# A change to a kernel

A Trainium2 kernel in raw Bass. Each change is traced through the code before it is run; then its result is given, and at the end why.

## The inputs

From the reference program:

~~~python
D_MODEL = 1024
BATCH = 1
SEQ = 512
DEPTH = 2
DEC_BATCH = 8
DEC_SEQ = 8
PAST_LEN = 4096
PAGE_SIZE = 128
EPS = 1e-6
NEG_BIG = -1e30
D_PLE = 256
GROUP_WIDTH = D_MODEL // 4
A_HEADS = 4
A_DK = GROUP_WIDTH // A_HEADS
A_DV = GROUP_WIDTH // A_HEADS
A_WIDTH = A_HEADS * A_DV
A_CHUNK = 16
B_HEADS = 4
B_DK = GROUP_WIDTH // B_HEADS
B_DV = GROUP_WIDTH // B_HEADS
B_WIDTH = B_HEADS * B_DV
B_QKV = 2 * B_HEADS * B_DK + B_WIDTH
B_CONV = 4
B_CHUNK = 64
C_WIDTH = GROUP_WIDTH
C_CONV = 31
D_GROUPS = 4
D_WIDTH = GROUP_WIDTH
D_GC = D_WIDTH // D_GROUPS
POOL_WINDOWS = (2, 4, 8, 16)
POOL_BUF = 15
MIX_WIDTH = A_WIDTH + B_WIDTH + C_WIDTH + D_WIDTH
IN_SIZES = (A_HEADS * A_DK, A_HEADS * A_DK, A_WIDTH, A_WIDTH, B_QKV, B_WIDTH, B_HEADS, B_HEADS, 2 * C_WIDTH, D_WIDTH)
IN_COLS = 2 * A_HEADS * A_DK + 2 * A_WIDTH + B_QKV + B_WIDTH + 2 * B_HEADS + 2 * C_WIDTH + D_WIDTH
PEER_HEADS = 8
PEER_NKEYS = 128
PEER_N = PEER_NKEYS * PEER_NKEYS
PEER_DKEY = 128
PEER_TOPK = 16
~~~

The reference program's inputs, by name, type and shape:

~~~text
x_prompt: float32 [1, 512, 1024]
x_sample: float32 [8, 8, 1024]
state_hgrn: float32 [2, 8, 4, 64, 64]
state_gdn: float32 [2, 8, 4, 64, 64]
state_gdn_conv: float32 [2, 8, 3, 768]
state_conf_conv: float32 [2, 8, 30, 256]
state_pool: float32 [2, 8, 15, 256]
p_prompt: float32 [2, 1, 512, 256]
p_sample: float32 [2, 8, 8, 256]
norm_mix: float32 [2, 1024]
w_in: float32 [2, 1024, 2824]
hgrn_lb_logits: float32 [2, 256]
hgrn_norm: float32 [2, 256]
gdn_conv_w: float32 [2, 4, 768]
gdn_a_log: float32 [2, 4]
gdn_dt_bias: float32 [2, 4]
gdn_norm: float32 [2, 64]
conf_dw_w: float32 [2, 31, 256]
conf_dw_b: float32 [2, 256]
conf_ln_g: float32 [2, 256]
conf_ln_b: float32 [2, 256]
pool_w: float32 [2, 4, 64, 64]
pool_scale: float32 [2, 256]
w_out: float32 [2, 1024, 1024]
norm_ffn: float32 [2, 1024]
peer_wq: float32 [2, 1024, 1024]
peer_keys: float32 [2, 8, 2, 128, 64]
peer_u: float32 [2, 16384, 1024]
peer_v: float32 [2, 16384, 1024]
norm_ple: float32 [2, 1024]
ple_gate_w: float32 [2, 1024, 1024]
ple_proj_w: float32 [2, 256, 1024]
norm_final: float32 [1024]
~~~

## The kernel

This version passes the check below. Parts that the changes do not touch are left out, as marked.

~~~python
from contextlib import ExitStack
import numpy as np
import concourse.bass as bass
from concourse import mybir
F32 = mybir.dt.float32
F32R = mybir.dt.float32r
U32 = mybir.dt.uint32
ALU = mybir.AluOpType
ACT = mybir.ActivationFunctionType
AX = mybir.AxisListType.X
D = 1024
KT = D // 128
DEPTH = 2
SEQ = 512
NB = 8
# ... lines 16 to 21 left out
ROWS = [128, 128, 128, 128, SAM]
COL = [0, 128, 256, 384, 512]
# ... lines 24 to 36 left out
NKEYS = 128
# ... lines 38 to 48 left out
HALF = TOK // 2
# ... lines 50 to 67 left out
SLOTS = 128
GSLOTS = 128
ALL_SLOTS = SLOTS + GSLOTS
LEAD = 24
CHUNK = 16
# ... lines 73 to 79 stand in the diff
MIXW = KT * TOK + 3 * D + KT * (256 + 8) + KT * D + 2 * TOK + 6 * (SEQ + 3 + 8 * 11) + NT * 264 + TMPW
UNION = 16784
RING = 3
LEVELS = {False: 7, True: 3}
FM = ["ca0", "cb0", "ca1", "cb1", "p0", "p1", "f0", "f1", "q0", "q1",
      "k0", "k1", "k2", "k3", "k4", "k5", "ga0", "ga1", "gb0", "gb1"]
FM_FIRST = 10
NFM = len(FM)
TMW = 256 + 8
NWF = 3
# ... lines 90 to 118 left out
    at, parts, n = {}, [], 0
    for name, a in put.items():
        a = np.asarray(a, np.float32)
        at[name] = (n, a.shape[1])
# ... lines 123 to 138 left out
class Engine:
    def __init__(self, eng, name, counts):
        self.eng, self.name, self.counts, self.waited = eng, name, counts, {}
    def wait_ge(self, sem, value):
        if value > self.waited.get(id(sem), 0):
            self.waited[id(sem)] = value
            self.eng.wait_ge(sem, value)
    def did(self, ins, *label):
        self.counts.up(self.name, 1, label)
    def sent(self, name, ins, *label):
        self.counts.up(name, 16, label)
def trunk(nc, din, dout, gates_dram, gelus_dram, known):
# ... lines 151 to 156 left out
    def sem(name):
        if name not in sems:
            sems[name] = ctx.enter_context(nc.semaphore(name))
        return sems[name]
    def at(*label):
        return 1 if known is None else known["marks"][label][1]
# ... lines 163 to 166 left out
    CAT, _ = constants()
# ... lines 168 to 199 left out
    XT = region(KT, TOK)
# ... lines 201 to 218 left out
    WF = region(NWF, D)
    WT = region(KT, TMW)
# ... lines 221 to 290 left out
    part = ExitStack()
# ... lines 292 to 344 left out
    WG = region(KT, D)
# ... lines 346 to 382 left out
    XL = region(KT, TOK)
    memory(phase, "mixed_gap", WFbase)
    memory(phase, "w_parts", NWF * D + KT * TMW, F32R)
    WFL = region(NWF, D)
    WTL = region(KT, TMW)
# ... lines 388 to 393 left out
    WTH = region(KT, TMW)
# ... lines 395 to 401 left out
    XH = region(KT, TOK)
    phase.close()
    def wf_high_at(j):
        if j >= FM_FIRST + 2:
            return HIGH_WT[:, j % 2]
        return HIGH_EL if j % 2 == 0 else HIGH_LA if j < 4 else HIGH_GA
# ... lines 408 to 423 left out
    def small(i, c0, w=4, R=None):
# ... lines 425 to 443 left out
    pe_done, act_done, dve_done, pool_done = sem("pe_done"), sem("act_done"), sem("dve_done"), sem("pool_done")
# ... lines 445 to 451 left out
    d_v = [sem(f"v_loaded{i}") for i in range(NVB)]
    d_ge = [sem(f"gelu_loaded{i}") for i in range(NVB)]
# ... lines 454 to 459 stand in the diff
    d_weight = [sem(f"weights_gathered{c}") for c in range(GSLOTS // CHUNK)]
    PAIR_RAW = [UA[:, 2:4], UD, US, RAW_U[:, :, 1]]
    PAIR_PARTS = [(PARTS_A[:, 0:2], PARTS_A[:, 2:4]), (HIGH_N, PARTS_D), (HIGH_C, LOW_S), (UR[:, :, 0], UR[:, :, 1])]
    LATE_RAW = [XN[:, 1], US[:, 0], US[:, 1]]
    LATE_PARTS = [(PARTS_D[:, 0], PARTS_D[:, 1]), (UR[:, 0, 0], UR[:, 0, 1]), (UR[:, 1, 0], UR[:, 1, 1])]
    def u_place(n):
        if n < NKEYS:
            slot = n // 2 % 4
            high, low = PAIR_PARTS[slot]
            return PAIR_RAW[slot][:, n % 2], high[:, n % 2], low[:, n % 2]
# ... lines 470 to 475 left out
        s, each = q % 3, len(range(q % 3, NL, 3))
# ... lines 477 to 497 left out
    def rows_of_step(g):
        return rows_of_unit(g) if g < UNITS else [TAIL[g - UNITS]]
    SLOT_AT = [0, 0, 0]
    for g in range(3, STEPS):
        SLOT_AT.append(SLOT_AT[-1] + (8 if len(rows_of_step(g)) == 2 else 5 if g < UNITS else 3 if g < STEPS - 2 else 0))
    def slots_of_step(g):
# ... lines 504 to 510 stand in the diff
    def halves(t, l, T):
        return t[:, 0:T].rearrange("p (n g w) -> p n g w", g=2, w=1 << l)
# ... lines 513 to 545 left out
    def _(eng):
        sp = Engine(eng, "sp_done", counts)
        def load_params(L):
            sp.sent("params_loaded", eng.dma_start(PAR, din["params"][L]).then_inc(sem("params_loaded"), 16), "params", L)
        for i in range(NT - 1):
            sp.sent(f"h{i}_loaded", eng.dma_start(H[:, i, :], din["x_prompt"][COL[i]:COL[i] + 128, :]).then_inc(sem(f"h{i}_loaded"), 16), "x", i)
            if i == 0:
                load_params(0)
                sp.sent("const_loaded", eng.dma_start(CONST, din["consts"]).then_inc(sem("const_loaded"), 16), "consts")
        sp.sent("h4_loaded", eng.dma_start(H[0:SAM, SAMPLE, :], din["x_sample"]).then_inc(sem("h4_loaded"), 16), "x", SAMPLE)
        def load_wf(L, j):
            sp.sent(f"wf{j % NWF}_loaded", eng.dma_start(WF[:, j % NWF, :], din["w_fm"][L, j]).then_inc(sem(f"wf{j % NWF}_loaded"), 16), "wf", L, j)
        def first_weights(L):
# ... lines 559 to 563 left out
            sp.sent("wt_loaded", eng.dma_start(WT, din["w_tm"][L]).then_inc(sem("wt_loaded"), 16), "wt", L)
            load_wf(L, 2)
        for L in range(DEPTH):
# ... lines 567 to 594 left out
                sp.sent(f"wf{j % NWF}_loaded", eng.dma_start(WF[:, j % NWF, :], din["w_fm"][L, j]).then_inc(sem(f"wf{j % NWF}_loaded"), 16), "wf", L, j)
# ... lines 596 to 614 left out
            for hh in range(2):
                r = slice(64 * hh, 64 * hh + 64)
                sp.sent("gs_p_stored", eng.dma_start(dout["gdn_p"][L, r], GSP[r, 0, :, r]).then_inc(sem("gs_p_stored"), 16), *(("gs_out", L) if hh else ()))
            sp.wait_ge(pe_done, at("filled", "go", L, SAMPLE - 1))
            for j in range(KT):
                if j >= NWF:
                    sp.wait_ge(dve_done, at("wq_low", L, j - NWF))
                sp.sent(f"wf{j % NWF}_loaded", eng.dma_start(WQ[:, j % NWF, :], din["peer_wq"][L, j]).then_inc(sem(f"wf{j % NWF}_loaded"), 16), "wqload", L, j)
                if j == 0:
                    sp.sent("keys_loaded", eng.dma_start(KEYS, din["peer_keys"][L]).then_inc(sem("keys_loaded"), 16), "keys", L)
            def load_u(n):
# ... lines 626 to 645 left out
                eng.dma_start(u_place(n)[0], din["peer_ut"][L, row]).then_inc(u_loaded(L, n)[0], 16)
# ... lines 647 to 658 left out
            for j in range(NKEYS):
# ... lines 660 to 663 left out
                eng.dma_start(VS[:, s, :], din["peer_v"][L, j]).then_inc(d_v[s], 16)
# ... lines 665 to 674 left out
                d = DENSE_ROWS.index(j)
                sp.wait_ge(d_gelu[d % 2], 16 * (NKEYS // 2 * L + d // 2 + 1))
                eng.dma_start(GE[:, s, :], dense_dram[j, :, 0:PW3]).then_inc(d_ge[s], 16)
# ... lines 678 to 688 stand in the diff
                sp.sent("gf_loaded", eng.dma_start(GF, din["norm_final"]).then_inc(sem("gf_loaded"), 16), "gf")
        for i in range(NT):
            sp.wait_ge(dve_done, at("y", i))
            dst = dout["y_prompt"][COL[i]:COL[i] + 128, :] if i < SAMPLE else dout["y_sample"]
            sp.sent(f"y{i % 2}_stored", eng.dma_start(dst, XN[0:ROWS[i], i % 2, :]).then_inc(sem(f"y{i % 2}_stored"), 16), "y_out", i)
# ... lines 694 to 696 left out
    def _(eng):
        pe = Engine(eng, "pe_done", counts)
        mm = eng.matmul
        PARTS = ((0, 0), (1, 0), (0, 1))
# ... lines 701 to 703 left out
        def turn(u, i):
            R = ROWS[i]
            pe.wait_ge(dve_done, at("xn", u, i))
            if u == 0 and i == 0:
                pe.wait_ge(sem("const_loaded"), at("consts"))
            for half in range(2):
                pe.wait_ge(*bank_free())
                b = fill("xt", u, i, half).rearrange("p (k r) -> p k r", k=4)
                for k in range(4):
                    ins = eng.transpose(b[:, k, 0:R], XN[0:R, i % 2, (4 * half + k) * 128:(4 * half + k + 1) * 128],
# ... lines 714 to 730 stand in the diff
        def feature_tile(L, j):
            feature_half(L, j, "p")
# ... lines 733 to 744 left out
        for L in range(DEPTH):
            if L == 0:
                for i in range(NT - 1):
                    turn(0, i)
            feature_half(L, 0, "p")
            feature_half(L, 1, "p")
            turn(3 * L, NT - 1)
            feature_half(L, 0, "s")
# ... lines 753 to 759 stand in the diff
                b = fill("zt", L, i)
                for k in range(KT):
                    for n, (wp, xp) in enumerate(PARTS):
                        ins = mm(b[0:R, 0:TMW], (XH, XL)[xp][:, k, COL[i]:COL[i] + R], (WTH, WTL)[wp][:, k, :],
                                 start=(k == 0 and n == 0), stop=(k == KT - 1 and n == 2))
                pe.did(ins.then_inc(pe_done, 1), "filled", "zt", L, i)
            def over_channels(what, src):
                for part, c0, c1 in (("p", 0, SEQ), ("s", SEQ, TOK)):
# ... lines 768 to 770 left out
                    for c in range(2):
                        ins = mm(b[:, 0:c1 - c0], ones, src[:, c, c0:c1], start=(c == 0), stop=(c == 1))
                    pe.did(ins.then_inc(pe_done, 1), "filled", what, L, part)
            def pool_out():
                pe.wait_ge(dve_done, at("pdiff", L))
                poolw = par("poolw").rearrange("p (c d) -> p c d", c=2)
                for c in range(2):
                    for part, c0, c1 in (("p", 0, SEQ), ("s", SEQ, TOK)):
# ... lines 779 to 784 left out
            def pair_scores(u):
# ... lines 786 to 790 left out
                else:
                    pe.wait_ge(pool_done, at("k_low", L, u))
# ... lines 793 to 795 left out
                    for i in range(SAMPLE):
                        cols = slice(COL[i], COL[i] + 128)
# ... lines 798 to 805 left out
                for two in range(2):
                    pe.wait_ge(*bank_free())
                    b = fill("hsc", L, u, two).rearrange("p (i h t) -> p i h t", i=2, h=2)
                    for n in range(2):
                        cols = slice(COL[2 * two + n], COL[2 * two + n] + 128)
# ... lines 811 to 844 left out
            def head_sums(i):
                R = ROWS[i]
                cols = slice(COL[i], COL[i] + R)
# ... lines 848 to 1166 left out
            def query_half(j, part):
                c0, c1 = (0, HALF) if part == "p" else (HALF, TOK)
# ... lines 1169 to 1297 left out
            for j in range(NKEYS):
# ... lines 1299 to 1301 left out
                for k in range(KT):
                    for m, (a, b) in enumerate(PARTS):
# ... lines 1304 to 1319 left out
            turn(3 * L + 2, GATHER)
            down_turned(0)
            for k in range(KT):
# ... lines 1323 to 1338 stand in the diff
                    ins = mm(b[0:R, :], PT[:, k, cols], WP[:, k, hs], start=(k == 0), stop=(k == 1))
                pe.did(ins.then_inc(pe_done, 1), "filled", "pp", L, i, half)
            ple_half(0, 0)
            down_turned(1)
            turn(3 * L + 2, 1)
            ple_half(0, 1)
            turn(3 * L + 2, 2)
            down_turned(2)
# ... lines 1347 to 1361 stand in the diff
            ple_half(SAMPLE, 1)
            if L + 1 < DEPTH:
                turn(3 * L + 3, 3)
    @block.scalar
    def _(eng):
        act = Engine(eng, "act_done", counts)
        A = eng.activation
        def rms(u, i):
# ... lines 1370 to 1380 left out
            act.did(A(SS[0:R, 5 + i:6 + i], SS[0:R, i:i + 1], ACT.Sqrt, scale=1.0 / D, bias=const("eps")[0:R]).then_inc(act_done, 1), "rms", u, i)
# ... lines 1382 to 1385 left out
        def head_squares(L, i):
# ... lines 1387 to 1390 left out
            act.did(A(HO[:, i, :, 0:R], b[:, 0:2, 0:R], ACT.Copy).then_inc(act_done, 1))
            act.did(A(HSQ[:, i, :, 0:R], b[:, 0:2, 0:R], ACT.Square).then_inc(act_done, 1), "drained", "ho", L, i)
            counts.same(("h_sq", L, i), ("drained", "ho", L, i))
        def head_roots(L, i):
# ... lines 1395 to 1399 left out
            act.did(A(HRT[:, :, 0:R], b[:, 0:2, 0:R], ACT.Sqrt, scale=1.0 / 64, bias=const("eps")).then_inc(act_done, 1), "drained", "h_ms", L, i)
        def take(L, j):
# ... lines 1402 to 1406 left out
            for part in "ps":
# ... lines 1408 to 1414 left out
                elif kind == "p":
                    for dst, piece, _, last in padded_parts(part, PX, c, PW, POOLB, PWS, b):
                        act.did(A(dst, piece, ACT.Copy).then_inc(act_done, 1), *(("drained",) + label if last else ()))
                elif kind == "k":
                    for dst, piece, _, last in padded_parts(part, QR, c, QW, BCONV - 1, QWS, b):
                        act.did(A(dst, piece, ACT.Copy).then_inc(act_done, 1), *(("drained",) + label if last else ()))
                elif kind == "f":
                    act.did(A(pick(LF), src, ACT.Sigmoid).then_inc(act_done, 1))
                    act.did(A(pick(KF), src, ACT.Sigmoid, scale=-1.0).then_inc(act_done, 1), "drained", *label)
# ... lines 1424 to 1429 left out
        def x_high(L, i):
            cols = slice(COL[i], COL[i] + ROWS[i])
            act.wait_ge(dve_done, at("drained", "xt", 3 * L, i, 1))
            act.did(A(XH[:, :, cols], XT[:, :, cols], ACT.Copy).then_inc(act_done, 1), "x_high", L, i)
        def wf_high(L, j):
            if j >= NFM:
                return
            if j >= 2:
# ... lines 1438 to 1443 stand in the diff
                for i in range(3):
                    rms(0, i)
                x_high(0, 0)
                rms(0, 3)
                wf_high(0, 0)
                x_high(0, 1)
                rms(0, SAMPLE)
                x_high(0, 2)
                wf_high(0, 1)
                x_high(0, 3)
            x_high(L, SAMPLE)
# ... lines 1455 to 1457 left out
            for j in range(FM_FIRST):
                take(L, j)
                wf_high(L, j + 2)
# ... lines 1461 to 1466 stand in the diff
                b = bank("zt", L, i)
                act.did(A(VT[0:R, i, :], b[0:R, 0:256], ACT.Copy).then_inc(act_done, 1))
                act.did(A(BA[0:R, i, :], b[0:R, 256:264], ACT.Copy).then_inc(act_done, 1), "drained", "zt", L, i)
# ... lines 1470 to 1476 left out
            wf_high(L, FM_FIRST + 2)
            act.wait_ge(dve_done, at("cyc", L))
            act.did(A(CQ[:, :, :], CY[:, :, :], ACT.Square).then_inc(act_done, 1), "cvar_in", L)
            for c in range(2):
                for part, c0, c1 in (("p", 0, SEQ), ("s", SEQ, TOK)):
                    act.wait_ge(pe_done, at("filled", "py", L, c, part))
                    b = bank("py", L, c, part)
                    act.did(A(MIXT[:, 6 + c, c0:c1], b[:, 0:c1 - c0], ACT.Copy, scale=par("pscale")[:, c:c + 1]).then_inc(act_done, 1), "drained", "py", L, c, part)
# ... lines 1485 to 1491 left out
            for part, c0, c1 in (("p", 0, SEQ), ("s", SEQ, TOK)):
                act.wait_ge(pe_done, at("filled", "cvar", L, part))
                b = bank("cvar", L, part)
                act.did(A(CQ[:, 0, c0:c1], b[:, 0:c1 - c0], ACT.Sqrt, scale=1.0 / 256, bias=const("eps")).then_inc(act_done, 1), "drained", "cvar", L, part)
# ... lines 1496 to 1502 left out
            act.wait_ge(pool_done, at("q_zero", L))
            for c in range(2):
                for hh in range(2):
                    r = slice(64 * hh, 64 * hh + 64)
                    act.did(A(QP[r, c, hh, :], ZQ[r, c, :], ACT.Copy).then_inc(act_done, 1), *(("q_plain", L, c) if hh else ()))
            def unit_exp(u):
# ... lines 1509 to 1511 left out
                act.did(A(v[:, :, 0, :], v[:, :, 0, :], ACT.Exp, scale=-1.0).then_inc(act_done, 1))
                act.did(A(v[:, :, 1, :], v[:, :, 1, :], ACT.Exp).then_inc(act_done, 1), "e", L, u)
            def turned_out(i):
# ... lines 1515 to 1519 left out
                act.did(A(KDT[0:R, i % 2, :], b[0:R, 0:256], ACT.Copy).then_inc(act_done, 1), "drained", "kdt", L, i)
# ... lines 1521 to 1644 left out
            def xr_high(i):
                cols = slice(COL[i], COL[i] + ROWS[i])
                act.wait_ge(dve_done, at("drained", "xt", 3 * L + 1, i, 1))
                act.did(A(XR[:, 0, :, cols], XT[:, :, cols], ACT.Copy).then_inc(act_done, 1), "xr_high", L, i)
            def queries(j, part):
                c0, c1 = (0, HALF) if part == "p" else (HALF, TOK)
# ... lines 1651 to 1653 left out
            def high_u(n):
# ... lines 1655 to 1663 left out
                raw, high, _ = u_place(n)
# ... lines 1665 to 1737 left out
            for pos, i in enumerate(TILES):
# ... lines 1739 to 1745 left out
                if i in SPREAD:
                    act.wait_ge(pe_done, at("filled", "it", L, i))
                    b = bank("it", L, i).rearrange("p (c r) -> p c r", c=4)
                    act.did(A(IT[:, :, COL[i] - DENSE0:COL[i] - DENSE0 + ACROSS[i]], b[:, 0:3, 0:ACROSS[i]], ACT.Copy).then_inc(act_done, 1), "drained", "it", L, i)
# ... lines 1750 to 1759 left out
            for u in range(UNITS):
# ... lines 1761 to 1763 left out
                for q in range(2):
                    act.wait_ge(scattered, 2 * (UNITS * L + u) + q + 1)
                    c = 8 * m + 4 * q
                    A(GBUF[:, b % 2, :, c:c + 4], PS[:, 4 + (u % 2) * 2 + q, :].rearrange("p (t i) -> p i t", t=4),
                      ACT.Copy).then_inc(gates_copied, 1)
                for q in rows_of_unit(u):
                    later_row(q)
            def v_row(j):
# ... lines 1772 to 1775 left out
                A(VR[:, s, 0, :], VS[:, s, :], ACT.Copy).then_inc(v_hi, 1)
                act.wait_ge(gated, n + 1)
                A(HR[:, s, 0, :], GE[:, s, :], ACT.Copy).then_inc(h_hi, 1)
# ... lines 1779 to 1788 left out
            def sigmoid(i, half):
                R = ROWS[i]
                act.wait_ge(pe_done, at("filled", "pg", L, i, half))
                b = bank("pg", L, i, half)
                if i >= 2:
                    act.wait_ge(dve_done, at("drained", "pp", L, i - 2, half))
                act.did(A(SG[0:R, i % 2, half * 512:(half + 1) * 512], b[0:R, :], ACT.Sigmoid).then_inc(act_done, 1), "drained", "pg", L, i, half)
# ... lines 1796 to 1798 left out
            rms(3 * L + 2, 1)
            sigmoid(0, 0)
# ... lines 1801 to 1815 stand in the diff
            sigmoid(3, 1)
            rms(3 * L + 3, 3)
            if L + 1 < DEPTH:
                x_high(L + 1, 1)
                wf_high(L + 1, 1)
            sigmoid(SAMPLE, 0)
            if L + 1 < DEPTH:
                x_high(L + 1, 2)
            sigmoid(SAMPLE, 1)
            rms(3 * L + 3, SAMPLE)
            if L + 1 < DEPTH:
                x_high(L + 1, 3)
    @block.gpsimd
# ... lines 1829 to 1850 stand in the diff
                pool.did(eng.memset(PX[:, c, 0:POOLB], 0.0).then_inc(pool_done, 1))
            for c in range(6):
                pool.did(eng.memset(QR[:, c, 0:BCONV - 1], 0.0).then_inc(pool_done, 1))
            pool.wait_ge(pool_done, count("pool_done"))
            pool.did(eng.memset(BA[64:128, SAMPLE, :], 0.0).then_inc(pool_done, 1), "halos", L)
            pool.wait_ge(sem("const_loaded"), at("consts"))
            pool.wait_ge(pool_done, at("halos", L))
# ... lines 1858 to 1865 stand in the diff
            pool.wait_ge(sem("pool_stored"), at("pool_out", L, 1))
            pool.did(eng.memset(QP, 0.0).then_inc(pool_done, 1), "q_zero", L)
            pool.did(eng.memset(KLOW, 0.0).then_inc(pool_done, 1))
            pool.wait_ge(pool_done, count("pool_done"))
            for u in range(2, HUNITS):
                l, c, T = unit_of(u)
                if u % 2 == 0 and FM_FIRST + 3 + u // 2 < NFM:
                    wf_low(L, FM_FIRST + 3 + u // 2)
# ... lines 1874 to 1878 left out
                pool.did(eng.tensor_tensor(halves(KLOW[:, c], l, T)[:, :, 0, :], halves(KF[:, c], l, T)[:, :, 0, :],
                                           halves(EE[:, u % 2], l, T)[:, :, 0, :], ALU.mult).then_inc(pool_done, 1), "k_low", L, u)
            pool.wait_ge(pe_done, at("w_in", L))
            for c in range(2):
                pool.wait_ge(act_done, at("xc", L, c))
                pool.did(eng.tensor_tensor(SQX[:, c, :], XC[:, c, :], XC[:, c, :], ALU.mult).then_inc(pool_done, 1), "sqx", L, c)
            pool.wait_ge(act_done, at("vt", L))
            pool.wait_ge(pe_done, at("filled", "hsc", L, HUNITS - 1, 0))
            for h in range(4):
                pool.did(eng.tensor_tensor(VM[0:SAM, h], bc(VT[0:SAM, SAMPLE, h * 64:(h + 1) * 64], 1, NB),
                                           bc(member_s[0:SAM], 2, 64), ALU.mult).then_inc(pool_done, 1), *(("vm", L) if h == 3 else ()))
            pool.wait_ge(dve_done, at("loga", L))
            pool.wait_ge(dve_done, at("logrows", L))
            def log_rows(i):
# ... lines 1893 to 1895 left out
                pool.did(eng.tensor_tensor(LB[0:R, i % 2, :, 0:R], bc(ones[0:R, 0:R], 1, 4), bc(small(i, LOGA), 2, R),
                                           ALU.mult).then_inc(pool_done, 1), "lb", L, i)
            def scaled(i):
# ... lines 1899 to 1903 left out
                pool.did(eng.tensor_tensor(QDN[0:R, i % 2], QKN[0:R, i % 2, 0:4], bc(small(i, EG), 2, 64), ALU.mult).then_inc(pool_done, 1), "qdn", L, i)
                pool.wait_ge(dve_done, at("eb", L))
                pool.did(eng.tensor_tensor(RH2[0:R, i], QKN[0:R, i % 2, 4:8], bc(small(i, EB), 2, 64), ALU.mult).then_inc(pool_done, 1))
                pool.wait_ge(act_done, at("ekd", L))
                pool.did(eng.tensor_tensor(KDEC[0:R, i], QKN[0:R, i % 2, 4:8], bc(small(i, EKD), 2, 64), ALU.mult).then_inc(pool_done, 1), "rhs", L, i)
# ... lines 1909 to 1913 left out
            for l, i in LEVEL_SEQ:
# ... lines 1915 to 1922 left out
                pool.did(eng.tensor_tensor(AM[0:R, n % RING, :, 0:R], DA[0:R, i, :, 0:R], bc(lev, 1, 4), ALU.mult).then_inc(pool_done, 1), "am", L, i, l)
            def low_u(n):
                pool.wait_ge(u_hi, LOADS * L + n + 1)
                raw, high, low = u_place(n)
                eng.tensor_tensor(low, raw, high.bitcast(F32), ALU.subtract).then_inc(u_low, 1)
            def gather_row(t):
                if t >= 4:
                    pool.wait_ge(row_used, ALL_SLOTS * L + t - 3)
                at_row = IDXG[:, 1, t:t + 1] if t < GSLOTS else IDX[:, 1, t - GSLOTS:t - GSLOTS + 1]
                eng.indirect_dma_start(out=GU[:, t % 4, :], out_offset=None,
                                       in_=din["peer_v"].rearrange("l i j d -> (l i j) d"),
                                       in_offset=bass.IndirectOffsetOnAxis(ap=at_row, axis=0))\
                    .then_inc(d_row[t % 4], 16)
# ... lines 1936 to 1941 left out
            def gather_weight(s):
                if s < SLOTS:
                    eng.indirect_dma_start(out=WGT[:, s:s + 1], out_offset=None,
                                           in_=dense_dram.rearrange("i j (t o) -> (i j t) o", o=1),
                                           in_offset=bass.IndirectOffsetOnAxis(ap=IDX[:, 0, s:s + 1], axis=0))\
                        .then_inc(d_picked[s // PCHUNK], 16)
# ... lines 1948 to 1957 left out
            for g in range(STEPS):
# ... lines 1959 to 1961 left out
                for m in slots_of_step(g + 1):
                    gather_row(m)
                    gather_natural(m + LEAD)
            for s in range(4):
                gather_row(GSLOTS + s)
            for i in range(2):
# ... lines 1968 to 1976 stand in the diff
        TT, TS, STT = eng.tensor_tensor, eng.tensor_scalar, eng.scalar_tensor_tensor
        def scale(u, i):
# ... lines 1979 to 1983 left out
        def turned(u, i):
            R = ROWS[i]
            gain = par("gain")[:, (u % 3) * 8:(u % 3) * 8 + 8]
            for half in range(2):
                dve.wait_ge(pe_done, at("filled", "xt", u, i, half))
                b = bank("xt", u, i, half).rearrange("p (k r) -> p k r", k=4)
                dve.did(TT(XT[:, 4 * half:4 * half + 4, COL[i]:COL[i] + R], b[:, :, 0:R],
                           bc(gain[:, 4 * half:4 * half + 4], 2, R), ALU.mult).then_inc(dve_done, 1), "drained", "xt", u, i, half)
        def head_out(L, i, kind, RT, ON, gate, w, k0):
            R = ROWS[i]
            cols = slice(COL[i], COL[i] + R)
# ... lines 1995 to 2005 left out
            for c in range(2):
                dve.did(STT(MIXT[:, k0 + c, cols], ON[:, c, 0:R], w[:, c:c + 1], gate[:, c, cols], ALU.mult, ALU.mult).then_inc(dve_done, 1), *((kind + "a", L, i) if c == 1 else ()))
        def add_h(L, i, half, label, u):
# ... lines 2009 to 2012 left out
            dve.did(TT(hs, hs, b[0:R, :], ALU.add).then_inc(dve_done, 1), "drained", label, L, i, half)
            if half == 1:
                counts.same(("h", u, i), ("drained", label, L, i, half))
        def x_low(L, i):
            cols = slice(COL[i], COL[i] + ROWS[i])
            dve.wait_ge(act_done, at("x_high", L, i))
            dve.did(TT(XL[:, :, cols], XT[:, :, cols], XH[:, :, cols].bitcast(F32), ALU.subtract).then_inc(dve_done, 1), "x_low", L, i)
# ... lines 2020 to 2022 left out
        for L in range(DEPTH):
# ... lines 2024 to 2033 left out
            if L == 0:
                dve.did(eng.memset(LBV[:, 0:2], 0.0).then_inc(dve_done, 1))
                dve.wait_ge(dve_done, count("dve_done"))
                dve.did(TS(LBV[:, 2:4], LBV[:, 0:2], -1.0, 1.0, ALU.mult, ALU.add).then_inc(dve_done, 1), "lb", L)
# ... lines 2038 to 2397 left out
            def xr_low(i):
                cols = slice(COL[i], COL[i] + ROWS[i])
# ... lines 2400 to 2421 left out
            for pos, i in enumerate(TILES):
# ... lines 2423 to 2489 left out
                if i == SAMPLE:
# ... lines 2491 to 2494 left out
                    dve.did(TS(IDX[:, 1, :], DOT, float(NKEYS * NKEYS * L), None, ALU.add).then_inc(dve_done, 1), "idx", L)
                    dve.wait_ge(dve_done, count("dve_done"))
                elif i == GATHER:
                    dve.did(TT(GATEG.rearrange("p (h k) -> p h k", h=H_), g3, bc(GSUM[:, 8:8 + H_], 2, TOPK), ALU.mult).then_inc(dve_done, 1))
                    dve.did(STT(WGTG, IGT[:, 0, :], float(NKEYS), IGT[:, 1, :], ALU.mult, ALU.add).then_inc(dve_done, 1))
                    dve.wait_ge(dve_done, count("dve_done"))
                    dve.did(TS(IDXG[:, 0, :], WGTG, const("gather_row"), None, ALU.add).then_inc(dve_done, 1))
                    dve.did(TS(IDXG[:, 1, :], WGTG, float(NKEYS * NKEYS * L), None, ALU.add).then_inc(dve_done, 1), "idxg", L)
# ... lines 2503 to 2521 left out
            def low_u(q):
                dve.wait_ge(u_hi, LOADS * L + NKEYS + q + 1)
                raw, high, low = u_place(NKEYS + q)
                TT(low, raw, high.bitcast(F32), ALU.subtract).then_inc(u_low_dve, 1)
            def add_natural(m):
                if m % CHUNK == 0:
                    c = slice(m, m + CHUNK)
                    dve.wait_ge(d_weight[m // CHUNK], 16 * CHUNK * (L + 1))
                    dve.did(TT(WGTG[:, c], WGTG[:, c], GATEG[:, c], ALU.mult).then_inc(dve_done, 1))
                    dve.wait_ge(dve_done, count("dve_done"))
                gathered(m)
                w = WGTG[:, m:m + 1]
                if m == 0:
                    ins = TS(XN[:, 0, :], GU[:, m % 4, :], w, None, ALU.mult)
                else:
                    ins = STT(XN[:, 0, :], GU[:, m % 4, :], w, XN[:, 0, :], ALU.mult, ALU.add)
                ins.then_inc(row_used, 1)
            def add_picked(m):
                t = GSLOTS + m
                if m % PCHUNK == 0:
                    c = slice(m, m + PCHUNK)
                    dve.wait_ge(d_picked[m // PCHUNK], 16 * PCHUNK * (L + 1))
                    dve.did(TT(WGT[:, c], WGT[:, c], GATE[:, c], ALU.mult).then_inc(dve_done, 1))
                    dve.wait_ge(dve_done, count("dve_done"))
                gathered(t)
                w = WGT[:, m:m + 1]
                if m == 0:
                    ins = TS(PICKSUM, GU[:, t % 4, :], w, None, ALU.mult)
                else:
                    ins = STT(PICKSUM, GU[:, t % 4, :], w, PICKSUM, ALU.mult, ALU.add)
                ins.then_inc(row_used, 1)
            one_hots(0)
            one_hots(1)
            low_u(1)
# ... lines 2556 to 2566 stand in the diff
                g = j // GROUP
                dve.wait_ge(d_gt[g % 2], 16 * (NKEYS // GROUP // 2 * L + g // 2 + 1))
                gt = GT[:, g % 2].rearrange("p b (i t) -> p b i t", i=GROUP)[:, :, j % GROUP, :]
# ... lines 2570 to 2572 left out
                TT(VR[:, s, 1, :], VS[:, s, :], VR[:, s, 0, :].bitcast(F32), ALU.subtract).then_inc(v_low, 1)
                if j == WEIGHED - 1:
                    dve.wait_ge(row_used, ALL_SLOTS * L + GSLOTS)
                    dve.did(TT(H[:, GATHER, :], H[:, GATHER, :], XN[:, 0, :], ALU.add).then_inc(dve_done, 1), "h", 3 * L + 2, GATHER)
                for m in slots_of_row(j):
                    add_picked(m)
                dve.wait_ge(h_hi, n + 1)
                dve.wait_ge(gated, n + 1)
                TT(HR[:, s, 1, :], GE[:, s, :], HR[:, s, 0, :].bitcast(F32), ALU.subtract).then_inc(h_low, 1)
                if j == TURN_ROW - 4:
                    scale(3 * L + 2, GATHER)
            def add_down(i):
                w = ACROSS[i]
                for half in range(2):
# ... lines 2587 to 2589 left out
                    dve.did(TT(hs, hs, b[0:w, :], ALU.add).then_inc(dve_done, 1), "drained", "vo", L, i, half)
                counts.same(("h", 3 * L + 2, i), ("drained", "vo", L, i, 1))
            def picked_done():
# ... lines 2593 to 2602 stand in the diff
                hs = slice(half * 512, (half + 1) * 512)
                dve.wait_ge(pe_done, at("filled", "pp", L, i, half))
                b = bank("pp", L, i, half)
                dve.wait_ge(act_done, at("drained", "pg", L, i, half))
                dve.did(TT(TP[0:R, i % 2, hs], SG[0:R, i % 2, hs], b[0:R, :], ALU.mult).then_inc(dve_done, 1), "drained", "pp", L, i, half)
                dve.wait_ge(dve_done, count("dve_done"))
                dve.did(TT(H[0:R, i, hs], H[0:R, i, hs], TP[0:R, i % 2, hs], ALU.add).then_inc(dve_done, 1), *(("h", 3 * L + 3, i) if half else ()))
            def next_scale(i):
                if L + 1 < DEPTH:
                    scale(3 * L + 3, i)
                    return
                R = ROWS[i]
                dve.wait_ge(sem("gf_loaded"), at("gf"))
                dve.wait_ge(act_done, at("rms", 3 * DEPTH, i))
                dve.did(eng.reciprocal(SS[0:R, 10 + i:11 + i], SS[0:R, 5 + i:6 + i]).then_inc(dve_done, 1))
                dve.wait_ge(dve_done, count("dve_done"))
                dve.did(STT(XN[0:R, i % 2, :], H[0:R, i, :], SS[0:R, 10 + i:11 + i], GF[0:R, :], ALU.mult, ALU.mult).then_inc(dve_done, 1), "y", i)
            def next_turned(i):
# ... lines 2621 to 2660 stand in the diff
    f = np.ascontiguousarray
    a = {}
    a["x_prompt"] = x["x_prompt"].reshape(SEQ, D)
# ... lines 2664 to 2671 left out
        c0 = start[name[:-1]] + 128 * int(name[-1])
        tiles.append(w[:, :, c0:c0 + 128].reshape(DEPTH, KT, 128, 128).transpose(0, 2, 1, 3).reshape(DEPTH, 128, D))
    a["w_fm"] = f(np.stack(tiles, 1))
    tm = np.concatenate([w[:, :, o[2]:o[2] + 256], w[:, :, o[6]:o[6] + 8]], 2)
    kt = lambda m: f(m.reshape(DEPTH, m.shape[1] // 128, 128, m.shape[2]).transpose(0, 2, 1, 3))
    a["w_tm"] = kt(tm)
    a["w_out"] = kt(x["w_out"])
    a["ple_gate"] = kt(x["ple_gate_w"])
# ... lines 2680 to 2690 left out
    rows = lambda s: f(s.reshape(DEPTH, NB, s.shape[2], -1, 128).transpose(0, 4, 3, 1, 2))
# ... lines 2692 to 2710 left out
def declared(nc, shapes):
    din = {k: nc.dram_tensor(k, v, F32, kind="ExternalInput").ap() for k, v in shapes.items()}
# ... lines 2713 to 2726 left out
    sp = lambda s: s.reshape(DEPTH, 2, 64, 2, 1, 64).transpose(0, 4, 3, 1, 2, 5).reshape(DEPTH, 1, 4, 64, 64)
# ... lines 2728 to 2733 left out
~~~

## The check

Each version is built for the chip and then run in the instruction-level simulator with its race detector on. The run must end, and the outputs must be finite and agree with the reference within bounds. A version can fail by a data race, a semaphore race, a deadlock, NaN or inf, wrong values, a read of memory that it has not written, or a refusal by the build. The simulator fills memory that was never written with NaN and refuses most reads of bytes that still belong to an earlier tile.

## Change 1, to the kernel above

~~~diff
--- before.py
+++ after.py
@@ -73,7 +73,7 @@
 PICKED = 8
 WEIGHTS_AHEAD = 12
 PCHUNK = 8
-IN_PASS = 24 * (NKEYS - PICKED) // 25
+IN_PASS = 8 * (NKEYS - PICKED) // 9
 TAIL_SLOTS = range(IN_PASS, SLOTS)
 WEIGHED = 32
 TMPW = 13271
@@ -454,6 +454,10 @@
     d_gt = [sem(f"gates_loaded{i}") for i in range(2)]
     v_hi, v_low, h_hi, h_low = sem("v_hi"), sem("v_low"), sem("h_hi"), sem("h_low")
     gated, v_done = sem("gated"), sem("v_done")
+    d_wlow = [sem(f"wf{i}_low_added") for i in range(NWF)]
+    d_wtlow = sem("wt_low_added")
+    def wf_lows(L, j):
+        return len(range(j % NWF, NFM, NWF)) * L + j // NWF + 1
     d_row = [sem(f"row_gathered{i}") for i in range(4)]
     row_used = sem("row_used")
     d_picked = [sem(f"picked_gathered{c}") for c in range(SLOTS // PCHUNK)]
@@ -504,7 +508,7 @@
         each, last = GSLOTS, SLOT_AT[-1]
         return range(each * SLOT_AT[g - 1] // last, each * SLOT_AT[g] // last) if 3 <= g < STEPS else []
     def slots_of_row(j):
-        return [m for m in range(IN_PASS) if PICKED + m * 25 // 24 == j]
+        return [m for m in range(IN_PASS) if PICKED + m * (NKEYS - PICKED) // IN_PASS == j]
     def unit_of(u):
         l, c = divmod(u - 2, 2)
         return (None, u, TOK) if u < 2 else (l, c, TOK if l < 3 else SEQ)
@@ -678,11 +682,12 @@
                 if j >= 16 and j % 8 == 0 and (j - 16) // 8 < KT:
                     k = (j - 16) // 8
                     sp.wait_ge(u_done, NKEYS * (L + 1))
-                    sp.sent(f"wg{k}_loaded", eng.dma_start(WG[:, k, :], din["ple_gate"][L, :, k]).then_inc(sem(f"wg{k}_loaded"), 16), "wg", L, k)
+                    sp.sent(f"wg{k}_loaded", eng.dma_start(WG[:, k, 0:512], din["ple_gate"][L, :, k, 0:512]).then_inc(sem(f"wg{k}_loaded"), 16), "wg", L, k)
                 if j == 90:
                     sp.sent("wp_loaded", eng.dma_start(WP, din["ple_proj"][L]).then_inc(sem("wp_loaded"), 16), "wp", L)
                 if j == 100:
                     sp.sent("pt_loaded", eng.dma_start(PT, din["p_t"][L]).then_inc(sem("pt_loaded"), 16), "pt", L)
+            sp.sent("wg_late", eng.dma_start(WG[:, :, 512:1024], din["ple_gate"][L, :, :, 512:1024]).then_inc(sem("wg_late"), 16), "wg_late", L)
             if L + 1 < DEPTH:
                 first_weights(L + 1)
             else:
@@ -714,17 +719,21 @@
                                         ident[0:R, 0:R])
                 pe.did(ins.then_inc(pe_done, 1), "filled", "xt", u, i, half)
         def feature_half(L, j, part):
-            pe.wait_ge(pool_done, at("wf_low", L, j))
-            w = (wf_high_at(j), WFL[:, j % NWF, :])
+            high, low = wf_high_at(j), WFL[:, j % NWF, :]
+            if part == "p":
+                pe.wait_ge(act_done, at("wf_high", L, j))
             c0, c1 = (0, HALF) if part == "p" else (HALF, TOK)
             for i in range(3) if part == "p" else range(NT):
                 pe.wait_ge(*made("x_low", L, i))
             pe.wait_ge(*bank_free())
             b = fill("z", L, j, part)
             for k in range(KT):
-                for n, (wp, xp) in enumerate(PARTS):
-                    ins = mm(b[:, 0:c1 - c0], w[wp][:, k * 128:(k + 1) * 128], (XH, XL)[xp][:, k, c0:c1],
-                             start=(k == 0 and n == 0), stop=(k == KT - 1 and n == 2))
+                mm(b[:, 0:c1 - c0], high[:, k * 128:(k + 1) * 128], XH[:, k, c0:c1], start=(k == 0), stop=False)
+            for k in range(KT):
+                mm(b[:, 0:c1 - c0], high[:, k * 128:(k + 1) * 128], XL[:, k, c0:c1], start=False, stop=False)
+            pe.wait_ge(d_wlow[j % NWF], 16 * wf_lows(L, j))
+            for k in range(KT):
+                ins = mm(b[:, 0:c1 - c0], low[:, k * 128:(k + 1) * 128], XH[:, k, c0:c1], start=False, stop=(k == KT - 1))
             pe.did(ins.then_inc(pe_done, 1), "filled", "z", L, j, part)
             if part == "s":
                 counts.same(("fm", L, j), ("filled", "z", L, j, "s"))
@@ -753,7 +762,7 @@
             feature_half(L, 1, "s")
             for j in range(2, FM_FIRST):
                 feature_tile(L, j)
-            pe.wait_ge(pool_done, at("wt_low", L))
+            pe.wait_ge(d_wtlow, 16 * (L + 1))
             for i in range(NT):
                 R = ROWS[i]
                 pe.wait_ge(*bank_free())
@@ -1323,16 +1332,19 @@
                 pe.wait_ge(sem(f"wg{k}_loaded"), at("wg", L, k))
             pe.wait_ge(sem("wp_loaded"), at("wp", L))
             pe.wait_ge(sem("pt_loaded"), at("pt", L))
-            def ple_half(i, half):
+            def ple_half(i, half, between=lambda: None):
                 R = ROWS[i]
                 cols = slice(COL[i], COL[i] + R)
                 hs = slice(half * 512, (half + 1) * 512)
                 pe.wait_ge(dve_done, at("drained", "xt", 3 * L + 2, i, 1))
+                if half == 1:
+                    pe.wait_ge(sem("wg_late"), at("wg_late", L))
                 pe.wait_ge(*bank_free())
                 b = fill("pg", L, i, half)
                 for k in range(KT):
                     ins = mm(b[0:R, :], XT[:, k, cols], WG[:, k, hs], start=(k == 0), stop=(k == KT - 1))
                 pe.did(ins.then_inc(pe_done, 1), "filled", "pg", L, i, half)
+                between()
                 pe.wait_ge(*bank_free())
                 b = fill("pp", L, i, half)
                 for k in range(2):
@@ -1347,15 +1359,14 @@
             ple_half(1, 0)
             ple_half(1, 1)
             ple_half(2, 0)
-            turn(3 * L + 2, 3)
-            ple_half(2, 1)
+            ple_half(2, 1, between=lambda: turn(3 * L + 2, 3))
             turn(3 * L + 2, SAMPLE)
+            ple_half(3, 0)
             if L + 1 < DEPTH:
                 turn(3 * L + 3, 0)
-            ple_half(3, 0)
+            ple_half(3, 1)
             if L + 1 < DEPTH:
                 turn(3 * L + 3, 1)
-            ple_half(3, 1)
             ple_half(SAMPLE, 0)
             if L + 1 < DEPTH:
                 turn(3 * L + 3, 2)
@@ -1438,6 +1449,8 @@
                 act.wait_ge(pe_done, at("fm", L, j - 2))
             act.wait_ge(sem(f"wf{j % NWF}_loaded"), at("wf", L, j))
             act.did(A(wf_high_at(j), WF[:, j % NWF, :], ACT.Copy).then_inc(act_done, 1), "wf_high", L, j)
+            act.wait_ge(act_done, at("wf_high", L, j))
+            act.did(A(WFL[:, j % NWF, :], wf_high_at(j).bitcast(F32), ACT.Copy, scale=-1.0).then_inc(act_done, 1), "wf_negated", L, j)
         act.wait_ge(sem("const_loaded"), at("consts"))
         for L in range(DEPTH):
             if L == 0:
@@ -1461,6 +1474,8 @@
                 if j == 4:
                     act.wait_ge(sem("wt_loaded"), at("wt", L))
                     act.did(A(WTH, WT, ACT.Copy).then_inc(act_done, 1), "wt_high", L)
+                    act.wait_ge(act_done, at("wt_high", L))
+                    act.did(A(WTL, WTH.bitcast(F32), ACT.Copy, scale=-1.0).then_inc(act_done, 1), "wt_negated", L)
             for i in range(NT):
                 R = ROWS[i]
                 act.wait_ge(pe_done, at("filled", "zt", L, i))
@@ -1801,15 +1816,15 @@
             rms(3 * L + 2, 2)
             sigmoid(0, 1)
             sigmoid(1, 0)
+            sigmoid(1, 1)
             rms(3 * L + 2, 3)
-            sigmoid(1, 1)
             rms(3 * L + 2, SAMPLE)
             sigmoid(2, 0)
+            sigmoid(2, 1)
             rms(3 * L + 3, 0)
-            sigmoid(2, 1)
             rms(3 * L + 3, 1)
+            sigmoid(3, 0)
             rms(3 * L + 3, 2)
-            sigmoid(3, 0)
             if L + 1 < DEPTH:
                 x_high(L + 1, 0)
                 wf_high(L + 1, 0)
@@ -1829,22 +1844,12 @@
     def _(eng):
         pool = Engine(eng, "pool_done", counts)
         def wf_low(L, j):
-            pool.wait_ge(act_done, at("wf_high", L, j))
-            pool.did(eng.tensor_tensor(WFL[:, j % NWF, :], WF[:, j % NWF, :], wf_high_at(j).bitcast(F32), ALU.subtract)
-                     .then_inc(pool_done, 1), "wf_low", L, j)
-        def x_low(L, i):
-            cols = slice(COL[i], COL[i] + ROWS[i])
-            pool.wait_ge(act_done, at("x_high", L, i))
-            pool.did(eng.tensor_tensor(XL[:, :, cols], XT[:, :, cols], XH[:, :, cols].bitcast(F32), ALU.subtract)
-                     .then_inc(pool_done, 1), "x_low", L, i)
+            pool.wait_ge(act_done, at("wf_negated", L, j))
+            eng.dma_start(WF[:, j % NWF, :], din["w_fm"][L, j], accum_op=ALU.add).then_inc(d_wlow[j % NWF], 16)
         for L in range(DEPTH):
             if L:
-                x_low(L, 0)
                 wf_low(L, 0)
-                x_low(L, 1)
                 wf_low(L, 1)
-                x_low(L, 2)
-                x_low(L, 3)
                 pool.wait_ge(dve_done, at("ple_done", L - 1))
             for c in range(2):
                 pool.did(eng.memset(CU[:, c, 0:CCONV - 1], 0.0).then_inc(pool_done, 1))
@@ -1858,8 +1863,8 @@
             for j in range(0 if L == 0 else 2, FM_FIRST + 4):
                 wf_low(L, j)
                 if j == 6:
-                    pool.wait_ge(act_done, at("wt_high", L))
-                    pool.did(eng.tensor_tensor(WTL, WT, WTH.bitcast(F32), ALU.subtract).then_inc(pool_done, 1), "wt_low", L)
+                    pool.wait_ge(act_done, at("wt_negated", L))
+                    eng.dma_start(WT, din["w_tm"][L], accum_op=ALU.add).then_inc(d_wtlow, 16)
             pool.wait_ge(act_done, at("cout", L))
             pool.wait_ge(act_done, at("pout", L))
             pool.wait_ge(sem("conf_stored"), at("conf_out", L, 1))
@@ -1968,9 +1973,15 @@
                 pool.wait_ge(d_gelu[i], 16 * (NKEYS // 2) * (L + 1))
             for s in range(WEIGHTS_AHEAD):
                 gather_weight(s)
-            for s in range(4, SLOTS):
+            for s in range(4, IN_PASS):
                 gather_row(GSLOTS + s)
                 gather_weight(s - 4 + WEIGHTS_AHEAD)
+            late_weights = list(range(IN_PASS - 4 + WEIGHTS_AHEAD, SLOTS))
+            for k, s in enumerate(TAIL_SLOTS):
+                gather_row(GSLOTS + s)
+                if k >= 3:
+                    for w in late_weights[4 * (k - 3):4 * (k - 2)]:
+                        gather_weight(w)
     @block.vector
     def _(eng):
         dve = Engine(eng, "dve_done", counts)
@@ -2556,11 +2567,12 @@
             for g in range(STEPS):
                 if 0 < g < UNITS - 1:
                     one_hots(g + 1)
-                for q in rows_of_step(g):
+                rows, slots = rows_of_step(g), list(slots_of_step(g))
+                for k, q in enumerate(rows):
                     if 0 < q < NL - 2:
                         low_u(q + 2)
-                for m in slots_of_step(g):
-                    add_natural(m)
+                    for m in slots[-(-len(slots) * k // len(rows)):-(-len(slots) * (k + 1) // len(rows))]:
+                        add_natural(m)
             for j in range(NKEYS):
                 n, s = NKEYS * L + j, j % NVB
                 dve.wait_ge(d_ge[s], 16 * (NKEYS // NVB * L + j // NVB + 1))
@@ -2593,10 +2605,14 @@
                 dve.wait_ge(row_used, ALL_SLOTS * (L + 1))
                 dve.did(TT(H[0:SAM, SAMPLE, :], H[0:SAM, SAMPLE, :], PICKSUM[0:SAM], ALU.add).then_inc(dve_done, 1), "h", 3 * L + 2, SAMPLE)
                 dve.did(TT(H[64:128, SPLIT, :], H[64:128, SPLIT, :], PICKSUM[64:128], ALU.add).then_inc(dve_done, 1), "picked", L)
+            for m in TAIL_SLOTS[:4]:
+                add_picked(m)
             turned(3 * L + 2, GATHER)
             add_down(1)
+            for m in TAIL_SLOTS[4:5]:
+                add_picked(m)
             scale(3 * L + 2, 1)
-            for m in TAIL_SLOTS[:3]:
+            for m in TAIL_SLOTS[5:8]:
                 add_picked(m)
             def ple_half(i, half):
                 R = ROWS[i]
@@ -2621,40 +2637,51 @@
                 if L + 1 < DEPTH:
                     dve.wait_ge(sem("params_loaded"), at("params", L + 1))
                     turned(3 * L + 3, i)
+            def next_low(i):
+                if L + 1 < DEPTH:
+                    x_low(L + 1, i)
             ple_half(0, 0)
             add_down(2)
             turned(3 * L + 2, 1)
             scale(3 * L + 2, 2)
-            for m in TAIL_SLOTS[3:8]:
+            for m in TAIL_SLOTS[8:12]:
                 add_picked(m)
             ple_half(0, 1)
             turned(3 * L + 2, 2)
-            for m in TAIL_SLOTS[8:]:
+            for m in TAIL_SLOTS[12:16]:
                 add_picked(m)
             ple_half(1, 0)
+            for m in TAIL_SLOTS[16:20]:
+                add_picked(m)
+            ple_half(1, 1)
+            for m in TAIL_SLOTS[20:]:
+                add_picked(m)
             picked_done()
             add_down(SPLIT)
             scale(3 * L + 2, 3)
-            ple_half(1, 1)
             scale(3 * L + 2, SAMPLE)
             ple_half(2, 0)
             turned(3 * L + 2, 3)
-            next_scale(0)
             ple_half(2, 1)
             turned(3 * L + 2, SAMPLE)
+            next_scale(0)
             next_scale(1)
+            ple_half(3, 0)
             next_turned(0)
             next_scale(2)
-            ple_half(3, 0)
+            ple_half(3, 1)
+            next_low(0)
             next_turned(1)
-            ple_half(3, 1)
             next_scale(3)
             ple_half(SAMPLE, 0)
+            next_low(1)
             next_turned(2)
             ple_half(SAMPLE, 1)
             counts.same(("ple_done", L), ("h", 3 * L + 3, NT - 1))
+            next_low(2)
             next_turned(3)
             next_scale(SAMPLE)
+            next_low(3)
     ctx.close()
     return {"marks": counts.marks, "banks": fills["banks"]}
 def inputs_laid_out(x):
~~~

### Trace

1. The hunks, in diff order.
 - `IN_PASS` changes from 115 to 8·120//9 = 106; `TAIL_SLOTS` becomes 106..127, 22 slots.
 - New semaphores: `d_wlow[0..2]`, `d_wtlow`; new count `wf_lows`.
 - `slots_of_row` gets a new divisor.
 - SP: `wg{k}` loads columns 0:512 only; `wg_late` loads 512:1024 for all k.
 - PE `feature_half`: waits and product order change; `zt` waits on `d_wtlow`.
 - PE `ple_half`: `wg_late` wait, `between` hook; turns reordered.
 - ACT: `wf_negated` into WFL, `wt_negated` into WTL; sigmoid/rms order.
 - Pool: `wf_low` and the WT low part become accumulating DMAs; `x_low` removed; late weight gathers regrouped.
 - DVE: naturals interleaved with `low_u`; tail picks spread; `next_low` added.

2. Does the accumulating DMA write the buffer that PE reads? It targets `WF[:, j % NWF, :]`, while PE reads `WFL[:, j % NWF, :]`. The layout has `memory(phase, "mixed_gap", WFbase)`, then `w_parts` of `NWF * D + KT * TMW`, with `WFL` and `WTL` as its regions. The gap ends at WF's base, and WF and WT have the same sizes in the same order, so WFL is an F32R view of WF's bytes and WTL of WT's. The old in-place subtraction agrees. ACT writes −high there and the DMA adds w, giving w − high. The sign is right.

3. Order on one WF slot, j=0. ACT copies WF to high, waits for `wf_high` on its own semaphore, then writes −high over WF. Pool waits `at("wf_negated", L, j)` before issuing the DMA. PE waits `wf_high`, uses high×XH and high×XL, then waits `d_wlow`. Each read follows its producer's completion. The negation destroys the raw w, but the addend comes again from `din["w_fm"]`.

4. Values of `d_wlow`. NFM=20: slots 0 and 1 have seven tiles, slot 2 has six. j=0, L=0 gives 16; j=18 gives 16·7=112; j=0, L=1 gives 16·8=128. For j=19: 7·L+6+1. `wf_low` is issued for 0..13, then 14 and up from the u loop, and at L=1 0 and 1 come first, then 2..13. Could two DMAs share a semaphore in flight? j+3 needs its reload; the printed waits for that reload are partly left out, but the slot held the low part for PE before, so the reload already had to follow PE's `fm`, and PE now waits for the DMA inside that group. `d_wtlow` has one DMA per layer, 16·(L+1).

5. Is the DMA legal? The Trainium skill's DMA page says accumulation is SWDGE only; this is issued from gpsimd, with float32 on both sides, so without a cast. Nothing else may touch the bytes during it; step 3 gives that. WT has 8·264 = 2112 elements per partition, and the page names a CCE maximum element count of 2048. Whether a longer run is split for the hardware is not said there. This stays a residual risk for H, for `w_tm` only; a WF row is 1024.
 The F32R side: ACT writes WFL and WTL as F32R, while the DMA uses the float32 names. Low is w − high without a further rounding, a small matter for values.

6. PE's accumulation group: `start=(k == 0)` only on the first of 24 matmuls, `stop` only on the last, one bank. All three products still occur. The wait inside leaves the bank held and nothing else starts a group there.

7. Lost ordering through `pool_done`? PE no longer waits on a Pool count after the halo memsets. Pool executes `pool.wait_ge(pool_done, at("halos", L))` before `wf_low` of 0 (L=0) and of 2 (L=1), so a DMA issued afterwards and its `d_wlow` carry that ordering. Closed. HIGH buffers: ACT's extra read is ordered before PE's `fm` through the DMA, so overwriters that follow PE follow the read.

8. `x_low` for L+1 on DVE. `next_low(0)` follows `ple_half(3,1)`. ACT's `x_high(L+1,0)` precedes `sigmoid(3,1)` and needs `next_turned(0)`, which DVE does before `ple_half(3,1)`. `next_low(1)` needs `x_high(1)`, before `sigmoid(SAMPLE,0)`, which needs `next_turned(1)`: earlier on DVE. `next_low(2)` and `next_low(3)` follow `next_turned(2)` and `next_turned(3)`; `x_high(3)` comes after `rms(SAMPLE)`, whose input is finished by `ple_half(SAMPLE,1)`. No cycle. SAMPLE was never Pool's in the removed block, and PE uses `made`, whose body is left out; the label stays the same.

9. The PLE order. DVE now finishes `ple_half(1,1)` before `add_down(SPLIT)`. ACT has `sigmoid(1,1)` moved ahead of `rms(3L+2, 3)`, so DVE does not wait for an rms that waits for it. PE's `turn(3L+2,3)` sits between pg(2,1) and pp(2,1); DVE does `turned(3)` before `ple_half(2,1)`: matched. `sigmoid(2,1)` needs pg(2,1) and DVE's earlier `ple_half(0,1)`, then rms(3L+3,0) and (…,1) supply `next_scale(0)` and `(1)`; then `sigmoid(3,0)` supplies `ple_half(3,0)`. `next_scale(2)` writes XN slot 0 after `next_turned(0)`; `next_scale(3)` follows `next_turned(1)`. After the down product of SPLIT, PE fills pg, pp for (1,0), (1,1), (2,0): six banks beyond the two held. With eight banks the wait first falls at pg(2,1), after DVE's `add_down(SPLIT)` can run. Closed.

10. Picks. m=105 lands on row 8+105·120//106 = 126, inside 128. Pool gathers weights 0..11, then s=4..105 adds 12..113; late weights are 114..127. Tail k=3 (row 109) issues 114..117, k=4 118..121, k=5 122..125, k=6 (row 112) 126 and 127. Pick 112 needs chunk 14, weights 112..119, issued by row 110, which waits only for pick 106. Pick 120 needs chunk 15, issued by row 112, which waits for pick 108. No cycle. DVE's slices 4+1+3+4+4+4+2 = 22, so `row_used` reaches 256·(L+1) before `picked_done`.

11. Naturals. With two rows and 5 slots the cuts are 0, 3, 5; with one row 0, 5. A step with no row would lose its slots; `SLOT_AT` treats two rows against otherwise, and `rows_of_unit` is left out. `TAIL` steps have one row. The order of m is unchanged.

12. WG. The first halves are waited per k; half 1 waits `wg_late` before any read of columns 512:1024. `ple_half(0,1)` is the first such read. The SP load follows `u_done` waits already met in the row loop.

13. Weighing: the riskiest access is the DMA addition under WF's name read as WFL, closed by `pe.wait_ge(d_wlow[j % NWF], 16 * wf_lows(L, j))` and the shared base. Residual: the 2112-element accumulate, first, then hidden aliases of buffers whose life grew in the tail. No printed line leads to a certain fault; the forecast is a pass.

Verdict before the run: it passes the check (chance of passing: 75 in 100).

### Result

The version was refused by the build.

~~~text
AssertionError: dma_start(accum_op=add): each DMA descriptor would accumulate 2112 source elements, over the DGE compute engine's limit of 2048 (NEURON_ISA_TPB_DMA_MAX_CCE_ELEMENT); on TRN2 such a descriptor aborts, hangs or returns wrong sums. Pass max_dma_last_dim=8192 (bytes) or smaller to split the rows.
  line 2750, in kernel: known = trunk(scratch, *declared(scratch, shapes), None)
  line 1843, in trunk: @block.gpsimd
  line 1867, in _: eng.dma_start(WT, din["w_tm"][L], accum_op=ALU.add).then_inc(d_wtlow, 16)
~~~

## Trying a fix

Step 5 named this as its residual risk: the `w_tm` row of 2112 elements against the 2048 limit that the message confirms. The `accum_op` call on `WT` must split its rows; 4224 bytes cuts 2112 into two runs of 1056. A `WF` row holds 1024 and stays.

~~~diff
--- before.py
+++ after.py
@@ -1865,5 +1865,5 @@
                 if j == 6:
                     pool.wait_ge(act_done, at("wt_negated", L))
-                    eng.dma_start(WT, din["w_tm"][L], accum_op=ALU.add).then_inc(d_wtlow, 16)
+                    eng.dma_start(WT, din["w_tm"][L], accum_op=ALU.add, max_dma_last_dim=4224).then_inc(d_wtlow, 16)
             pool.wait_ge(act_done, at("cout", L))
             pool.wait_ge(act_done, at("pout", L))
~~~

Each descriptor now accumulates 1056 elements, below 2048, and 4224 bytes divide the 8448-byte row exactly. It remains one DMA with one completion increment, so `16 * (L + 1)` on `d_wtlow` still holds. The two runs cover disjoint bytes. What remains is a fault hidden behind the refusal: a left-out alias in the reordered tail, or the low part written as float32 and read through `WTL`. A pass is more likely. Chance of passing: 82 in 100.

The patched version read memory that it had not written, or went out of bounds.

~~~text
RuntimeError: Attempt to read data for sbuf tensor mixers (id: 9) accessed memory that's potentially conflicting with
  - w_parts (line 171, 
~~~

### A second try, on top of the first

The first fault is gone: the build accepts the split, and the refusal it hid now shows. The message, cut after `line 171`, reports a read under `mixers` of bytes that belong to `w_parts`. `WFL` and `WTL` are regions of `w_parts`, placed at `WFbase`; `WF` and `WT` likely lie in `mixers`. ACT writes the negated high part through `WFL`, so the bytes pass to `w_parts`. The new `eng.dma_start(WF[:, j % NWF, :], ...)` then reads its destination, to add to it, under the other name. Sharing an address, as step 2 found, is not sharing ownership. The addition has to name the tensor that ACT wrote and PE reads. `WT` has the same slip. Naming `WFL` and `WTL` also keeps every writer of these operands in F32R.

~~~diff
--- before.py
+++ after.py
@@ -1846,5 +1846,5 @@
         def wf_low(L, j):
             pool.wait_ge(act_done, at("wf_negated", L, j))
-            eng.dma_start(WF[:, j % NWF, :], din["w_fm"][L, j], accum_op=ALU.add).then_inc(d_wlow[j % NWF], 16)
+            eng.dma_start(WFL[:, j % NWF, :], din["w_fm"][L, j], accum_op=ALU.add).then_inc(d_wlow[j % NWF], 16)
         for L in range(DEPTH):
             if L:
@@ -1865,5 +1865,5 @@
                 if j == 6:
                     pool.wait_ge(act_done, at("wt_negated", L))
-                    eng.dma_start(WT, din["w_tm"][L], accum_op=ALU.add, max_dma_last_dim=4224).then_inc(d_wtlow, 16)
+                    eng.dma_start(WTL, din["w_tm"][L], accum_op=ALU.add, max_dma_last_dim=4224).then_inc(d_wtlow, 16)
             pool.wait_ge(act_done, at("cout", L))
             pool.wait_ge(act_done, at("pout", L))
~~~

ACT's write, the addition and PE's reads now all go through `w_parts`, while the raw loads stay under `WF` and `WT`, each rewritten before it is read. Addresses, sizes and counts do not change. The new risk is the float32r destination: the DMA counts as a cast, which the gpsimd queue may do, but the build could refuse a cast joined to an addition. Left-out aliases in the tail remain as well. A pass is likelier than not. Chance of passing: 66 in 100.

The patched version passed the check.

The run confirms the split and the renaming together; no run took the renaming alone, and the patched version was not run on a chip. Placing `WF` in `mixers` was a guess at left-out lines. The cut message names no instruction; that the refusal is gone once only the additions' destinations are renamed shows that the read was theirs. The split removes the long descriptor. The renaming changes no address: it satisfies the check's rule on who owns the bytes, and its one other effect is that the sum is written as float32r. Two half-row DMAs with a doubled count could replace the split.

## Why change 1 failed

Two rules decide. The first comes from the build's message and agrees with the Trainium skill's DMA page, which gives the CCE maximum element count on trn2: a contiguous row counts as one run unless it is split. The second is the simulator's: most reads must go through the tensor that now owns the bytes, and an accumulating DMA reads its destination as well as writing it.

Before the change Pool's `tensor_tensor` protected both places. It made no descriptors, and it read the raw weights under `WF` and `WT` while no write through `WFL` or `WTL` had claimed those bytes since their load.

On a chip. The build refuses this version, so no program exists and nothing reaches a chip.

The trace in hindsight. Step 5 went wrong. It formed the right number, "8·264 = 2112 elements per partition", set it beside the limit of 2048, and then left it as "a residual risk for H", on the assumption that an unseen split might rescue a plain `dma_start` of contiguous rows. The printed line passes no splitting argument, and the skill's DMA page says that one descriptor moves one contiguous run of the last dim. With its two free dims merged, a WT row is one such run.

Step 2 took a shared base for a shared name. It saw that ACT writes through `WFL` and that the DMA targets `WF`, and did not set this against the check's rule on bytes that still belong to an earlier tile. Step 5 came near it again with "the DMA uses the float32 names", and weighed it as a matter of values.

Step 13 repeated both mistakes: it called the DMA addition under WF's name closed by the wait "and the shared base", and ended with "No printed line leads to a certain fault".

Step 10 holds: the last late weights, 126 and 127, are issued at k = 6, after row 112, which waits only for pick 108, so chunk 15 is complete for pick 120.

To carry over. For any accumulating DMA, multiply out the contiguous run that one descriptor moves and compare it with the 2048-element CCE limit; an overrun with no split in the code is a finding, not a leftover risk. Count the destination as a read too, and name it by the tensor that last wrote those bytes.
